# A change to a kernel

A Trainium2 kernel in raw Bass. Each change is traced through the code before it is run; then its result is given, and at the end why.

## The inputs

From the reference program:

~~~python
D_MODEL = 1024
BATCH = 1
SEQ = 256
DEPTH = 2
D_FF = 2816
RWKV_HEADS = 8
RWKV_HEAD_DIM = 64
RWKV_WIDTH = RWKV_HEADS * RWKV_HEAD_DIM
RWKV_DECAY_RANK = 32
RWKV_A_RANK = 32
RWKV_GATE_RANK = 96
MLSTM_HEADS = 4
MLSTM_HEAD_DIM = 128
MLSTM_WIDTH = MLSTM_HEADS * MLSTM_HEAD_DIM
MLSTM_CONV = 4
MLSTM_CHUNK = 128
RWKV_COLS = 3 * RWKV_WIDTH + RWKV_DECAY_RANK + RWKV_A_RANK + RWKV_GATE_RANK
MLSTM_COLS = 4 * MLSTM_WIDTH + 2 * MLSTM_HEADS
GATE_COLS = 2 * D_MODEL
N_IN = RWKV_COLS + MLSTM_COLS + GATE_COLS
RMS_EPS = 1e-6
RWKV_GN_EPS = 64e-5
MLSTM_NORM_EPS = 1e-5
L2_EPS = 1e-12
kernel_name = 'hybrid_rwkv7_mlstm_macaron_adaln'
~~~

The reference program's inputs, by name, type and shape:

~~~text
x: float32 [1, 256, 1024]
c: float32 [1, 1024]
ada_w: float32 [2, 1024, 9216]
ada_b: float32 [2, 9216]
norm_g: float32 [2, 3, 1024]
ffn_w_in: float32 [2, 2, 1024, 5632]
ffn_w_out: float32 [2, 2, 2816, 1024]
mix_w_in: float32 [2, 1024, 5800]
rwkv_mu: float32 [2, 1696]
rwkv_w0: float32 [2, 512]
rwkv_w_up: float32 [2, 32, 512]
rwkv_a0: float32 [2, 512]
rwkv_a_up: float32 [2, 32, 512]
rwkv_g_up: float32 [2, 96, 512]
rwkv_k_k: float32 [2, 512]
rwkv_k_a: float32 [2, 512]
rwkv_r_k: float32 [2, 8, 64]
rwkv_ln_g: float32 [2, 512]
rwkv_ln_b: float32 [2, 512]
mlstm_conv_w: float32 [2, 4, 1024]
mlstm_conv_b: float32 [2, 1024]
mlstm_gate_b: float32 [2, 8]
mlstm_ln_g: float32 [2, 512]
branch_w_rwkv: float32 [2, 512, 1024]
branch_w_mlstm: float32 [2, 512, 1024]
mix_w_out: float32 [2, 1024, 1024]
final_g: float32 [1024]
~~~

## The kernel

This version passes the check below. Parts that the changes do not touch are left out, as marked.

~~~python
from contextlib import ExitStack
import numpy as np
import concourse.bass as bass
from concourse import mybir
F32 = mybir.dt.float32
ALU = mybir.AluOpType
ACT = mybir.ActivationFunctionType
AXX = mybir.AxisListType.X
P = 128
D = 1024
KT = D // P
T = 256
# ... lines 13 to 23 left out
NH = 4
# ... lines 25 to 51 left out
USES = NC + N_MIX + NC
FFN_FILL, FFN_CELLS = [2] * PAIRS_FF + [1] * PAIRS_FF, [4] * PAIRS_FF + [2] * PAIRS_FF
FILL = FFN_FILL + [len(b) for b in PROJ] + [2] * KT + [1] * 4 + [1] * 4 + FFN_FILL
CELLS = FFN_CELLS + [3] * (N_PROJ + KT + 4) + [2] * 4 + FFN_CELLS
HELD_FROM, HELD_TO = NC + 4, U_BRANCH + 2
def ring_places():
    last, places, held, had = [-1] * RING_CELLS, [], [], []
# ... lines 59 to 62 left out
    for u in range(DEPTH * USES):
# ... lines 64 to 70 left out
        size = CELLS[u % USES]
# ... lines 72 to 82 left out
    i, at = PAIR_NAMES.index(label), 2 if buffers else 1
# ... lines 84 to 123 left out
    before, done = 0.0, []
# ... lines 125 to 147 left out
    def step(self, label=None, layer=None):
        self.count += 1
        if label is not None:
            key = (self.layer if layer is None else layer, label)
            assert key not in self.labels, key
            self.labels[key] = self.count
        return self.sem, 1
    def close(self):
        self.numbers[self.name] = self.labels
    def at(self, l, label):
        if self.known is None:
            return self.sem, 1
        return self.sem, self.known[(l, label)]
    def last(self, l=None):
        return self.sem, self.count
def trunk(nc, numbers, x_in, c_in, ada_w, ada_b, norm_g, ffn_w_in, ffn_w_out, mix_w_in, rwkv_mu, rwkv_w0,
          rwkv_w_up, rwkv_a0, rwkv_a_up, rwkv_g_up, rwkv_k_k, rwkv_k_a, rwkv_r_k, rwkv_ln_g, rwkv_ln_b,
          conv_w, conv_b, gate_b, mlstm_ln_g, branch_r, branch_m, w_out, final_g, out):
    with ExitStack() as ctx:
        def sb(name, shape):
            return ctx.enter_context(nc.sbuf_tensor(name, shape, F32))
        def sem(name):
            return ctx.enter_context(nc.semaphore(name))
        def view(flat, *shape):
            names = "abcd"[:len(shape)]
            return flat.rearrange("p (" + " ".join(names) + ") -> p " + " ".join(names),
                                  **dict(zip(names, shape)))
# ... lines 175 to 199 left out
        up_g = sb("up_g", [96, RW])
        ident = sb("ident", [P, P])
        ones = sb("ones", [P, T])
# ... lines 203 to 208 stand in the diff
        reset = sb("reset", [P, T])
        eps = sb("eps", [P, 4])
        raw = sb("raw", [P, 12, T + 1])
        raw_wa = sb("raw_wa", [100, T + 1])
        raw_g = sb("raw_g", [96, T + 1])
        low_wa = sb("low_wa", [64, T])
        low_g = sb("low_g", [96, T])
        y_both = sb("y_both", [P, 8, T])
        nle = sb("nle", [P, 8])
# ... lines 218 to 224 stand in the diff
        def carve(*shape):
            size = int(np.prod(shape))
            flat = arena[:, taken[0]:taken[0] + size]
            taken[0] += size
# ... lines 229 to 254 left out
        rows_m = carve(6, T)
        wk = carve(4, P)
        c_aug = carve(NH, 129)
        q_in = carve(4, P)
        prep = taken[0]
        v_aug = carve(TT, NH, 129)
        sig_o = carve(4, T)
        e_t = carve(8, P)
        qk = view(qk_flat, 8, T)
        taken[0] = prep
        sw, cum, aa, kk, kp, d_neg = (carve(2, T) for n in range(6))
# ... lines 266 to 291 left out
        ps = ctx.enter_context(nc.psum_tensor("ps", [P, 8, 512], F32))
        def quad(b):
            return view(ps[:, b, :], 4, P)
        def duo(b):
            return view(ps[:, b, :], 2, T)
# ... lines 297 to 318 left out
        PE = Steps("pe_done", numbers, sem("pe_done"))
        DV = Steps("dve_done", numbers, sem("dve_done"))
        AC = Steps("act_done", numbers, sem("act_done"))
        PO = Steps("pool_done", numbers, sem("pool_done"))
        def slot(l, use, size=SLOT):
# ... lines 324 to 372 left out
        def _(sp):
# ... lines 374 to 380 left out
            def ffn(l, half):
                win = ffn_w_in[l:l + 1, half, :, :].rearrange("a (k p) (g n) -> p (a k) g n", p=P, g=2)
                for p in range(PAIRS_FF):
                    use, col = up_use(half, p), 2 * P * p
                    room(l, use)
                    rows = slice(KT // 2 if l == half == p == 0 else 0, KT)
                    for g in range(2):
                        sp.dma_start(up_weights(l, half, p)[:, rows, g, :], win[:, rows, g, col:col + 2 * P])\
                          .then_inc(full_of(l, use), 16)
                for p in range(PAIRS_FF):
                    use, row = down_use(half, p), 2 * P * p
                    room(l, use)
                    sp.dma_start(view(slot(l, use, 2048), 2, D),
                                 ffn_w_out[l:l + 1, half, row:row + 2 * P, :].rearrange("a (c p) n -> p (a c) n", p=P))\
# ... lines 395 to 405 left out
            for l in range(DEPTH):
# ... lines 407 to 409 left out
                for b, pieces in enumerate(PROJ):
# ... lines 411 to 416 left out
                for ct in range(KT):
                    use = U_GATES + ct
                    room(l, use)
                    for n, col in enumerate((C_GR, C_GM)):
                        sp.dma_start(view(slot(l, use, 2048), 2, 8, P)[:, n],
                                     win[:, :, col + ct * P:col + ct * P + P]).then_inc(full_of(l, use), 16)
                for n in range(4):
                    use = U_BRANCH + n
                    cols = slice(n % 2 * 512, n % 2 * 512 + 512)
# ... lines 426 to 428 left out
                    sp.dma_start(view(slot(l, use, 2048), 4, 512),
                                 (branch_m, branch_r)[n // 2][ll, :, cols].rearrange("a (k p) n -> p (a k) n", p=P))\
# ... lines 431 to 445 left out
        def _(po):
            def fill(tile, value, label=None):
                if PO.last(None)[1]:
                    po.wait_ge(*PO.last(None))
                po.memset(tile, value).then_inc(*PO.step(label))
            def keep(tile, op, base, pattern, cm, other, label=None):
                po.wait_ge(*PO.last(None))
                po.affine_select(out=tile, in_=tile, compare_op=op, fill=other, base=base,
                                 pattern=pattern, channel_multiplier=cm).then_inc(*PO.step(label))
            for u in range(2):
                po.dma_start(ada_stage[:, u], first_rows(0, u)).then_inc(ada_full[u], 16)
            fill(ident[:, :], 0.0)
            keep(ident[:, :], ALU.not_equal, 0, [[-1, P]], 1, 1.0, "ident")
            fill(ones[:, :], 1.0, "ones")
            for n, value in enumerate((RMS_EPS, GN_EPS, ML_EPS, float(np.log(2.0 ** 8)))):
                fill(eps[:, n:n + 1], value, "eps" if n == 3 else None)
            fill(spread[:, :], 0.0)
            for q in range(4):
                keep(spread[:, :], ALU.not_equal, -32 * q, [[-1, 32]], 1, 1.0, "spread" if q == 3 else None)
            fill(rows_b[:, :], 0.0, "rows_b")
            fill(cols_m[:, :], 0.0)
            fill(raw[:, :, 0:1], 0.0)
            fill(raw_wa[:, 0:1], 0.0)
# ... lines 469 to 471 left out
            fill(headsum[:, :], 1.0)
            keep(headsum[:, 64:128], ALU.is_ge, -64, [[0, 64]], 1, 0.0)
            keep(headsum[:, 0:64], ALU.is_ge, 63, [[0, 64]], -1, 0.0)
# ... lines 475 to 480 stand in the diff
                v = view(tile, P // size, size)
                keep(v, ALU.is_ge, 0, [[-size, P // size], [0, size]], 1, 0.0)
                keep(v, ALU.is_ge, size - 1, [[size, P // size], [0, size]], -1, 0.0)
            def of_chunks(tile):
                for c in range(2):
                    po.wait_ge(*PO.last(None))
                    rows = slice(64 * c, 64 * c + 64)
                    po.tensor_copy(tile[rows, :], full[rows, rows]).then_inc(*PO.step())
            full = y_r[:, 0, 0:P]
            for n, (size, first) in enumerate(((16, 1), (64, 0), (64, 1), (64, 0))):
                fill(full, 1.0)
                keep(full, ALU.is_ge, -first, [[1, P]], -1, 0.0)
                diagonal_blocks(full, size)
                of_chunks(mask_t[:, n, :])
            for n, size in enumerate((16, 32, 64)):
                fill(full, 1.0)
                keep(full, ALU.is_ge, -1, [[-1, P]], 1, 0.0)
                diagonal_blocks(full, size)
                of_chunks(mask_n[:, n, :])
            for n in (2, 1):
                po.wait_ge(*PO.last(None))
                po.tensor_tensor(mask_n[:, n, :], mask_n[:, n, :], mask_n[:, n - 1, :], ALU.subtract)\
                  .then_inc(*PO.step("constants" if n == 1 else None))
            for l in range(DEPTH):
                for half in range(2):
                    for n, (layer, col) in enumerate(ada_blocks(l, half)):
                        for h in range(UNITS):
                            v = ADA_BEFORE[l, half] * UNITS + n * UNITS + h
                            po.wait_ge(ada_done, 4 * (v + 1) if v < 2 else 16 + 2 * (v - 1))
                            if v == 0:
                                po.wait_ge(*landed(0, up_use(0, 1)))
                            if half and n == 0:
                                po.wait_ge(*DV.at(l, "merge 3"))
                            po.dma_start(wide_stage(v), unit_rows(layer, col, h)).then_inc(ada_full[v % 2], 16)
            PO.close()
        @block.scalar
        def _(ac):
            def act(out_, in_, func, label=None, **kw):
                nc.scalar.activation(out_, in_, func, **kw).then_inc(*AC.step(label))
            def scaled_ahead(l, name):
                for k in range(KT):
                    if k % 2 == 0:
                        ac.wait_ge(*DV.at(l, f"x {name} {k // 2}"))
                    act(scaled[:, k, 0:T], x[:, k, :], ACT.Identity, f"scaled {name} {k}", scale=scale_c[:, k:k + 1])
# ... lines 525 to 527 left out
            def root(l, name):
                ac.wait_ge(*PE.at(l, f"sum {name}"))
                act(rs[:, :], ps[:, 6, 0:T], ACT.Ln, scale=1.0 / D, bias=eps[:, 0:1])
                ac.wait_ge(*AC.last())
                act(rs[:, :], rs[:, :], ACT.Exp, f"rs {name}", scale=-0.5)
            def modulated(l, name, tiles=(0, 1, 2, 4, 6)):
                for k in tiles:
                    ac.wait_ge(*DV.at(l, f"normed {name} {max(k, k // 2 * 2 + (k > 1))}"))
                    act(hT[:, k, :], hT[:, k, :], ACT.Identity, f"hT {name} {k}",
                        scale=scale_c[:, k:k + 1], bias=shift_c[:, k:k + 1])
# ... lines 538 to 541 left out
            def ffn(l, half, before):
                nc.scalar.preload_act_table(ACT.Silu)
                for s in range(STEPS):
# ... lines 545 to 568 left out
                    nc.scalar.activation(part[:, 0, :], ps[:, bank_x, 0:256], ACT.Copy).then_inc(x_copied, 1)
# ... lines 570 to 572 left out
                    nc.scalar.activation(part[:, 1, :], ps[:, bank_x, 0:256], ACT.Copy).then_inc(x_copied, 1)
                    ac.wait_ge(z_products, 2 * i + 1)
                    nc.scalar.activation(part[:, 2, :], ps[:, bank_z, 0:256], ACT.Copy).then_inc(z_copied, 1)
                    ac.wait_ge(x_products, 3 * i + 3)
                    nc.scalar.activation(part[:, 3, :], ps[:, bank_x, 0:256], ACT.Copy).then_inc(x_copied, 1)
                gates_of(l, half, PAIRS_FF - 1)
                ac.wait_ge(*PE.at(l, f"P1 {half}"))
                act(quarters[:, 0, :, 0, :], quad(0), ACT.Copy, f"P1 {half}")
# ... lines 581 to 583 left out
            def params_of(l, first=0, end=N_PARAM_DMAS):
                def rows(src):
                    return src.rearrange("a (r p) -> (a r) p", p=P)
                ll = slice(l, l + 1)
                params = (
                    (rows_a[R_ADA:R_ADA + 72, :], rows(ada_b[ll, :])),
                    (rows_a[R_NORM:R_NORM + 24, :], norm_g[ll, :, :].rearrange("a n (r p) -> (a n r) p", p=P)),
                    (rows_b[RB_MU:RB_MU + 12, :], rows(rwkv_mu[ll, 0:C_WA])),
                    (rows_b[RB_MUWA:RB_MUWA + 1, 0:64], rwkv_mu[ll, C_WA:C_G]),
                    (rows_b[RB_MUG:RB_MUG + 1, 0:96], rwkv_mu[ll, C_G:C_Q]),
                    (rows_b[RB_W0:RB_W0 + 4, :], rows(rwkv_w0[ll, :])),
                    (rows_b[RB_A0:RB_A0 + 4, :], rows(rwkv_a0[ll, :])),
                    (rows_b[RB_KK:RB_KK + 4, :], rows(rwkv_k_k[ll, :])),
                    (rows_b[RB_KA:RB_KA + 4, :], rows(rwkv_k_a[ll, :])),
                    (rows_b[RB_RK:RB_RK + 4, :], rwkv_r_k[ll, :, :].rearrange("a (r h) n -> (a r) (h n)", h=2)),
                    (rows_b[RB_LNG:RB_LNG + 4, :], rows(rwkv_ln_g[ll, :])),
                    (rows_b[RB_LNB:RB_LNB + 4, :], rows(rwkv_ln_b[ll, :])),
                    (rows_b[RB_CW:RB_CW + 32, :], conv_w[ll, :, :].rearrange("a w (r p) -> (a w r) p", p=P)),
                    (rows_b[RB_CB:RB_CB + 8, :], rows(conv_b[ll, :])),
                    (rows_b[RB_MLG:RB_MLG + 4, :], rows(mlstm_ln_g[ll, :])),
# ... lines 604 to 612 left out
            for t in range(TT):
                for n in range(2):
                    ac.wait_ge(*PE.at(None, f"x turned {t} {n}"))
                    act(x[:, 4 * n:4 * n + 4, t * P:t * P + P], quad(2 * t + n), ACT.Copy, f"x {t} {n}")
# ... lines 617 to 621 left out
            for n in range(2):
                ac.wait_ge(*PE.at(None, f"row {n}"))
                act(xn[0:1, n, 0:BLOCK], ps[0:1, n, :], ACT.Copy, f"row {n}")
                ac.wait_ge(*DV.at(None, f"factors {n}"))
                modulated(None, "start", ((0, 1, 2), (4, 6))[n])
            ac.wait_ge(*PO.at(None, "rows_b"))
            for l in range(DEPTH):
                AC.layer = l
                ffn(l, 0, (l - 1, "half 1") if l else (None, "start"))
                ac.wait_ge(*PO.at(None, "constants"))
# ... lines 632 to 634 left out
                def raw_tiles(first, bank, label):
                    ac.wait_ge(*PE.at(l, label))
                    act(raw[:, first:first + 2, 1:T + 1], duo(bank), ACT.Copy, label)
                def conv_tiles(first, bank, label):
                    ac.wait_ge(*PE.at(l, label))
                    act(conv_in[:, first:first + 2, 3:T + 3], duo(bank), ACT.Copy, label)
                def first_of(label):
# ... lines 642 to 645 left out
                    act(parts_of(label)[1], ps[:, bank, 0:P], ACT.Copy, f"{label} first")
                def gates(place):
                    for s in gate_steps(place):
                        if s % 16 == 15:
                            ct = s // 16
                            ac.wait_ge(*PE.at(l, f"gates {ct}"))
                            act(branch_gates[:, ct], duo(GATE_BANK[ct]), ACT.Sigmoid, f"gates {ct}")
                def sigmoids(g):
                    ac.wait_ge(*PE.at(l, f"up w {g}"))
                    ac.wait_ge(*PE.at(l, f"up {g}"))
                    for n, (dst, rows) in enumerate(((sw, RB_W0), (aa, RB_A0))):
                        for q in range(2):
                            p = 2 * g + q
                            act(dst[:, q, :], duo(6 + n)[:, q, :], ACT.Sigmoid, f"sigmoids {g}" if n and q else None,
                                bias=par_b[:, rows + p:rows + p + 1])
                    for q in range(2):
# ... lines 662 to 664 left out
                        act(kk[:, q, :], raw[:, 4 + p, 1:T + 1], ACT.Square, f"kk squared {g}" if q else None,
                            scale=par_b[:, RB_KK + p:RB_KK + p + 1])
                def decays(g):
                    ac.wait_ge(*DV.at(l, f"cum {g}"))
                    act(d_neg[:, :, :], cum[:, :, :], ACT.Exp, scale=DECAY)
                    act(sw[:, :, :], sw[:, :, :], ACT.Exp, scale=-DECAY)
                    act(pend[:, g, :], nle[:, :], ACT.Exp)
                    ac.wait_ge(*AC.last())
                    act(cum[:, :, :], cum[:, :, :], ACT.Exp, f"decays {g}", scale=-DECAY)
                    ac.wait_ge(*DV.at(l, f"kk floor {g}"))
                    act(kk[:, :, :], kk[:, :, :], ACT.Ln, scale=2.0 ** 16)
                    ac.wait_ge(*AC.last())
                    act(kk[:, :, :], kk[:, :, :], ACT.Exp, f"kk norm {g}", scale=-0.5, bias=eps[:, 3:4])
                ac.wait_ge(*PE.at(l, "low rank"))
                act(raw_wa[:, 1:T + 1], ps[0:100, 1, 0:256], ACT.Identity, "low rank w",
                    bias=par_b[0:100, RB_BI:RB_BI + 1])
                act(raw_g[:, 1:T + 1], ps[0:96, 1, 256:512], ACT.Copy, "low rank")
                ac.wait_ge(*PE.at(l, "k 0"))
# ... lines 683 to 692 stand in the diff
                act(R[:, fa, :], R[:, fa, :], ACT.Exp, scale=-1.0)
                ac.wait_ge(*AC.last(l))
                act(R[:, fa, :], R[:, fa, :], ACT.Ln, "ln f", bias=1.0)
                first_of("k 1")
                ac.wait_ge(*DV.at(l, "m rows"))
                act(R[:, en, :], R[:, en, :], ACT.Exp, scale=-1.0)
                act(R[:, wi, 0:P], R[:, c_, 0:P], ACT.Exp, bias=tiny[:, 1:2])
                act(R[:, wi, P:T], R[:, m_, P:T], ACT.Exp, "m exps", scale=-1.0, bias=tiny[:, 2:3])
# ... lines 701 to 716 left out
                act(e_t[:, :, :], e_t[:, :, :], ACT.Exp, "e")
                ac.wait_ge(*DV.at(l, "convolved"))
                act(qk[:, :, :], qk[:, :, :], ACT.Silu, "qk ready")
                ac.wait_ge(*PE.at(l, "o 0"))
                act(sig_o[:, 0:2, :], duo(0), ACT.Sigmoid, "o 0")
                ac.wait_ge(*PE.at(l, "k turned"))
                for h in range(NH):
                    act(wk[:, h, :], quad(6)[:, h, :], ACT.Copy, "wk" if h == 3 else None,
                        scale=cols_m[:, 16 + h:17 + h])
                for b in range(2):
                    ac.wait_ge(*PE.at(l, f"state {b}"))
                    act(c_aug[:, 2 * b:2 * b + 2, :], duo(4 + b)[:, :, 0:129], ACT.Copy, f"state {b}")
                ac.wait_ge(*PE.at(l, "o 1"))
                act(sig_o[:, 2:4, :], duo(1), ACT.Sigmoid, "o 1")
                first_of("gates 0")
                ac.wait_ge(*DV.at(l, "m variance"))
                act(stat[:, 1, 0:8], stat[:, 1, 0:8], ACT.Sqrt, "m deviation", scale=1.0 / P, bias=eps[:, 2:3])
# ... lines 734 to 739 left out
                for g in range(2):
# ... lines 741 to 743 left out
                    for name, dst, bank in (("v", v_tm, 0), ("a", az, 2), ("b", b_tm, 1), ("k", k_tm, 3)):
                        ac.wait_ge(*PE.at(l, f"turned {name} {g}"))
                        if name == "a":
                            act(az[:, :, 0:64], view(ps[:, bank, :], 8, 64), ACT.Copy, f"turned a {g}")
                        else:
                            act(dst[:, :, :, :], view(ps[:, bank, :], 2, 2, P), ACT.Copy, f"turned {name} {g}")
                    gates(f"masks {g} b")
                    def copy(label, dst, bank):
                        for n in range(2):
                            four = slice(4 * n, 4 * n + 4)
                            ac.wait_ge(*PE.at(l, f"{label} {g} {n}"))
                            act(dst[:, four, :], view(ps[:, 3 * n + bank, 0:256], 4, 64), ACT.Copy, f"{label} {g} {n}")
# ... lines 756 to 761 left out
                    act(az[:, :, 64:128], view(ps[:, 1, :], 8, 64), ACT.Copy, f"z0 {g}")
                    gates(f"inverse {g} b")
                    copy("g32", p2, 1)
                    if g:
                        ac.wait_ge(*DV.at(l, "r 0 variance"))
                        act(stat[:, 1, 0:8], stat[:, 1, 0:8], ACT.Sqrt, "r 0 deviation", scale=1.0 / 64,
# ... lines 768 to 771 left out
                    for n in range(2):
                        ac.wait_ge(*PE.at(l, f"uz {g} {n}"))
                        act(uz[:, 4 * n:4 * n + 4, :], quad(3 * n), ACT.Copy, f"uz {g} {n}")
                    ac.wait_ge(*PE.at(l, f"h {g}"))
                    h_c = h_s.rearrange("p (q c) n -> p c q n", q=2)
                    act(h_c[:, 0::2], view(ps[:, 4, 0:256], 2, 2, 64), ACT.Copy)
                    act(h_c[:, 1], view(ps[:, 5, 0:128], 2, 64), ACT.Copy, f"h {g}")
# ... lines 779 to 782 left out
                act(stat[:, 1, 0:8], stat[:, 1, 0:8], ACT.Sqrt, "r 1 deviation", scale=1.0 / 64, bias=eps[:, 1:2])
                gates("tail")
                for p in range(3):
# ... lines 786 to 788 left out
                    act(out_parts[:, 7, :], ps[:, 2 * p, 0:P], ACT.Copy, f"out first {p}")
# ... lines 790 to 805 left out
            act(rstd[:, :], ps[:, 0, 0:TT], ACT.Sqrt, "root", scale=1.0 / D, bias=eps[:, 0:1])
            ac.wait_ge(*DV.at("end", "rstd"))
            for t in range(TT):
                ac.wait_ge(*PE.at("end", f"x turned {t} 1"))
                act(xn[:, t, 512:1024], ps[:, END_BANKS[2 * t + 1], :], ACT.Identity, f"out {t} 1", scale=rstd[:, t:t + 1])
            AC.close()
        @block.vector
        def _(dv):
            V = nc.vector
            def link(l, ins, label=None):
                ins.then_inc(*DV.step(label))
                dv.wait_ge(*DV.last(l))
            def free(ins, label=None):
                ins.then_inc(*DV.step(label))
# ... lines 820 to 995 left out
            def token_sums(l, name):
                dv.wait_ge(*PO.at(None, "constants"))
# ... lines 998 to 1135 left out
            for l in range(DEPTH):
# ... lines 1137 to 1142 left out
                dv.wait_ge(*PO.at(None, "constants"))
# ... lines 1144 to 1167 left out
                def pair(label, dst):
# ... lines 1169 to 1177 left out
                    link(l, V.tensor_tensor(sums[:, 1:3, :], sums[:, 0:1, :].broadcast_to([P, 2, P]),
# ... lines 1179 to 1203 left out
                        shift(raw[:, i, 1:T + 1], raw[:, i, 0:T], par_b[:, RB_MU + i:RB_MU + i + 1],
                              raw[:, i, 1:T + 1], f"shifted {i}", shift_tmp[:, i % 2, :])
                def gate_rows():
                    dv.wait_ge(*AC.at(l, "ln f"))
# ... lines 1208 to 1221 stand in the diff
                def prep_first(g):
                    pair = slice(2 * g, 2 * g + 2)
                    bonus = sets[g][3][:, 0]
# ... lines 1225 to 1238 left out
                    for q in range(2):
                        p = 2 * g + q
                        free(V.scalar_tensor_tensor(bonus[:, q, :], raw[:, p, 1:T + 1], par_b[:, RB_RK + p:RB_RK + p + 1],
                                                    kp[:, q, :], ALU.mult, ALU.mult),
                             f"bonus weights {g}" if q else None)
                    dv.wait_ge(*PE.at(l, f"kk norm {g}"))
                    free(V.tensor_scalar(kk[:, :, :], duo(4), L2_EPS * L2_EPS, None, ALU.max), f"kk floor {g}")
                def prep_last(g):
                    ar, bt, kt, hats = sets[g]
                    pair = slice(2 * g, 2 * g + 2)
                    r_, k_, v_ = (raw[:, 4 * n + 2 * g:4 * n + 2 * g + 2, 1:T + 1] for n in range(3))
                    dv.wait_ge(*PE.at(l, f"bonus {g}"))
                    free(V.tensor_tensor(y_r[:, pair, :], duo(5), v_, ALU.mult), f"bonus {g}")
                    dv.wait_ge(*AC.at(l, f"kk norm {g}"))
                    for q in range(2):
                        p = 2 * g + q
                        free(V.scalar_tensor_tensor(kk[:, q, :], k_[:, q, :], par_b[:, RB_KK + p:RB_KK + p + 1],
                                                    kk[:, q, :], ALU.mult, ALU.mult))
                    dv.wait_ge(*DV.last(l))
                    link(l, V.tensor_tensor(aa[:, :, :], kk[:, :, :], aa[:, :, :], ALU.mult))
# ... lines 1259 to 1262 left out
                    chunk_end = pend[:, g, :].unsqueeze(2).broadcast_to([P, 8, 64])
                    free(V.tensor_tensor(bt[:, :, :], aa[:, :, :], d_neg[:, :, :], ALU.mult))
                    link(l, V.tensor_tensor(kt[:, :, :], kp[:, :, :], d_neg[:, :, :], ALU.mult))
                    free(V.scalar_tensor_tensor(ar[:, :, :, 0, :], by_tile(kk), -1.0, by_tile(sw), ALU.mult, ALU.mult))
# ... lines 1267 to 1269 left out
                def convolved(first, label=None):
                    if label is not None:
                        dv.wait_ge(*AC.at(l, label))
                    for i in (first, first + 1):
# ... lines 1274 to 1276 left out
                                                par_b[:, RB_CB + i:RB_CB + i + 1], ALU.mult, ALU.add))
                        for w in range(3):
                            link(l, V.scalar_tensor_tensor(qk[:, i, :], conv_in[:, i, w:w + T], tap(w), qk[:, i, :],
                                                           ALU.mult, ALU.add),
# ... lines 1281 to 1287 stand in the diff
                dv.wait_ge(*AC.at(l, "low rank"))
                shift(raw_wa[0:64, 1:T + 1], raw_wa[0:64, 0:T], par_b[0:64, RB_MUWA:RB_MUWA + 1], low_wa[:, :], None,
                      shift_tmp[0:64, 0, :])
                shift(raw_g[:, 1:T + 1], raw_g[:, 0:T], par_b[0:96, RB_MUG:RB_MUG + 1], low_g[:, :],
# ... lines 1292 to 1306 left out
                pair_sums("mk 1")
                conv_pair("mk 0", 4)
                prep_last(1)
                conv_pair("mk 1", 6)
# ... lines 1311 to 1321 stand in the diff
                free(V.memset(v_aug[:, :, :, 128:129], 1.0))
                for t in range(TT):
                    dv.wait_ge(*PE.at(l, f"mv {t}"))
                    free(V.tensor_copy(v_aug[:, t, :, 0:128], quad(2 + t)), f"mv {t}")
                dv.wait_ge(*AC.at(l, "e"))
                scale = float(P) ** -0.5
                for c in range(2):
                    dv.wait_ge(*PE.at(l, f"scores {c}"))
                    free(V.scalar_tensor_tensor(e_t[:, 4 * c:4 * c + 4, :], quad(4 + c), scale,
                                                e_t[:, 4 * c:4 * c + 4, :], ALU.mult, ALU.mult), f"weights {c}")
                dv.wait_ge(*PE.at(l, "inter spread"))
                free(V.scalar_tensor_tensor(q_in[:, :, :], quad(7), scale, qk[:, 0:4, P:T], ALU.mult, ALU.mult),
                     "q_in")
                pair_sums("gates 0")
                pair_sums("gates 1")
                dv.wait_ge(*PE.at(l, "num"))
                num = ps[:, 4:8, :].rearrange("p a (b c) -> p (a b) c", b=2)
                den, size = stat[:, 3, 0:8], stat[:, 2, 0:8]
                link(l, V.tensor_copy(den, num[:, :, 128:129].rearrange("p a b -> p (a b)")))
                link(l, V.scalar_tensor_tensor(size, den, -1.0, den, ALU.mult, ALU.max))
                link(l, V.tensor_tensor(size, size, cols_m[:, 8:16], ALU.max))
                link(l, V.reciprocal(stat[:, 2, 0:8], stat[:, 2, 0:8]))
                ym4 = yn_m.rearrange("p a (b c) -> p a b c", b=4)
                for c in range(2):
                    free(V.tensor_tensor(ym4[:, c], num[:, 4 * c:4 * c + 4, 0:128],
                                         stat[:, 2, 4 * c:4 * c + 4].unsqueeze(2).broadcast_to([P, 4, P]),
                                         ALU.mult), "num read" if c else None)
                dv.wait_ge(*DV.last(l))
# ... lines 1350 to 1353 left out
                for h in range(NH):
# ... lines 1355 to 1357 left out
                    free(V.scalar_tensor_tensor(y_m[:, h, :], duo(4 + h // 2)[:, h % 2, :],
# ... lines 1359 to 1361 left out
                for g in range(2):
# ... lines 1363 to 1367 left out
                    for q in range(2):
                        dv.wait_ge(*PE.at(l, f"m_t {g} {q}"))
                        for h in range(2):
                            free(V.tensor_tensor(m_t[:, 4 * q + h:4 * q + h + 3:2], view(ps[:, 2 * h + q, :], 2, 4, 64),
                                                 mask_t[:, :, :].unsqueeze(1).broadcast_to([P, 2, 4, 64]), ALU.mult),
                                 f"m_t {g} {2 * h + q}")
                    dv.wait_ge(*PE.at(l, f"m_n {g}"))
                    for m in range(3):
                        free(V.tensor_tensor(m_n[:, m].rearrange("p (e h) n -> p h e n", h=2),
                                             ps[:, 4:6, 0:256].rearrange("p h (e n) -> p h e n", n=64),
                                             mask_n[:, m, :].unsqueeze(1).unsqueeze(1).broadcast_to([P, 2, 4, 64]),
                                             ALU.mult), f"m_n {g} {m}")
                        if m == 0:
                            dv.wait_ge(*DV.at(l, f"m_t {g} 3"))
                            free(V.tensor_tensor(xt[:, :, :], m_t[:, :, 0, :],
                                                 ident2[:, :].unsqueeze(1).broadcast_to([P, 8, 64]), ALU.add),
# ... lines 1384 to 1404 left out
                    for size, label in ((32, "xt 8"), (64, "xt 32")):
                        for n in range(2):
                            grow(label, n)
                            dv.wait_ge(*DV.last(l))
                            flipped(f"x{size}", n, p2t, xt)
# ... lines 1410 to 1415 left out
                    free(V.tensor_tensor(view(diag.rearrange("p a b -> p (a b)"), 2, 2, 64),
                                         ident2[:, :].unsqueeze(1).unsqueeze(1).broadcast_to([P, 2, 2, 64]),
                                         view(pend[:, g, :], 2, 4)[:, :, 1:3].unsqueeze(3).broadcast_to([P, 2, 2, 64]),
# ... lines 1419 to 1440 left out
                for p in range(4):
                    scratch = y_tmp[:, p % 2, :]
                    dv.wait_ge(*PE.at(l, f"y turned {p // 2}"))
                    link(l, V.tensor_scalar(scratch, duo(2 * (p // 2))[:, p % 2, :], par_b[:, RB_LNG + p:RB_LNG + p + 1],
# ... lines 1445 to 1523 left out
        def _(pe):
            def mm(out_, lhsT, rhs, start=True, stop=True, **kw):
                return nc.tensor.matmul(out_, lhsT, rhs, start=start, stop=stop, **kw)
            def turn(out_, in_):
                n = in_.shape[0]
                return nc.tensor.transpose(out_, in_, ident[0:n, 0:n])
# ... lines 1530 to 1565 left out
            def ffn(l, half, name, before):
# ... lines 1567 to 1620 left out
                def last_sums():
# ... lines 1622 to 1630 left out
                    if half and l + 1 == DEPTH:
                        pe.wait_ge(g_full, 16)
                        turn(ps[:, 7, 128:136], rows_c[:, :]).then_inc(*PE.step("final column"))
# ... lines 1634 to 1680 left out
            pe.wait_ge(*PO.at(None, "ident"))
            turn(ps[:, 4, 0:8], rows_c[:, :]).then_inc(*PE.step("c columns"))
            pe.wait_ge(x_full, 16)
            pe.wait_ge(*PO.at(None, "spread"))
# ... lines 1685 to 1698 left out
            def row_columns(n, at):
                pe.wait_ge(*AC.at(None, f"row {n}"))
# ... lines 1701 to 1714 left out
            ada_row(0, 0, KT).then_inc(*PE.step("row 0"))
# ... lines 1716 to 1722 left out
            ada_row(1, 0, ROW_TILES).then_inc(*PE.step("row 1"))
# ... lines 1724 to 1730 left out
            for l in range(DEPTH):
                PE.layer = l
                ffn(l, 0, "half 0", (l - 1, "half 1") if l else (None, "start"))
                pe.wait_ge(*PO.at(None, "constants"))
# ... lines 1735 to 1739 left out
                def product(out_, w, cols, tokens=None, after=False):
                    for k in range(KT):
                        if after:
                            hT_ready(l, "half 0", k)
                        if tokens is None:
                            last = mm(out_, w[:, k, cols], hT[:, k, :], start=(k == 0), stop=(k == KT - 1))
                        else:
                            last = mm(out_, hT[:, k, tokens], w[:, k, cols], start=(k == 0), stop=(k == KT - 1))
# ... lines 1748 to 1751 left out
                def tile(bank, n, w, at, rows=P, label=None, after=False):
                    last = product(ps[0:rows, bank, n * 256:n * 256 + 256], w, slice(at, at + rows), after=after)
# ... lines 1754 to 1787 left out
                def gates(place):
                    for s in gate_steps(place):
# ... lines 1790 to 1796 left out
                        last = mm(duo(GATE_BANK[ct])[:, half, :], w[:, k, :], hT[:, k, :], start=(k == 0),
# ... lines 1798 to 1804 left out
                def r_up(g):
                    for q in range(2):
                        p = 2 * g + q
                        for n, rows in enumerate((slice(0, 32), slice(32, 64))):
                            last = mm(duo(6 + n)[:, q, :], up_wa[rows, p * P:p * P + P], low_wa[rows, :])
# ... lines 1810 to 1812 left out
                def kk_norm(g):
                    pe.wait_ge(*AC.at(l, f"kk squared {g}"))
                    mm(ps[:, 4, :], headsum[:, :], kk.rearrange("p q n -> p (q n)")).then_inc(*PE.step(f"kk norm {g}"))
                def bonus(g):
                    pe.wait_ge(*DV.at(l, f"bonus weights {g}"))
# ... lines 1818 to 1826 stand in the diff
                      lambda k: w[:, k, 2 * P:3 * P]).then_inc(*PE.step("proj 0"))
                owed[0] = True
                w = block_of(1)
                tile(1, 0, w, 0, rows=100, after=True)
                tile(1, 1, w, 128, rows=96, label="low rank")
                tile(0, 1, w, 224, label="k 0")
# ... lines 1833 to 1840 stand in the diff
                tile(0, 0, w, 256)
                owed[0] = True
                pe.wait_ge(*AC.at(l, "tanh"))
                pe.wait_ge(*DV.at(l, "low rank shifted"))
# ... lines 1845 to 1855 left out
                bonus(0)
# ... lines 1857 to 1869 left out
                pe.wait_ge(*DV.at(l, "kk floor 0"))
# ... lines 1871 to 1874 left out
                pe.wait_ge(*DV.at(l, "bonus 0"))
                bonus(1)
# ... lines 1877 to 1881 left out
                def values(half, at, *tiles):
                    for t in tiles:
                        last = product(ps[:, 2 + t, half * 256:half * 256 + 256], w, slice(at, at + 256),
                                       slice(t * P, t * P + P))
                        if half:
                            last.then_inc(*PE.step(f"mv {t}"))
                values(0, 128, 0, 1)
# ... lines 1889 to 1902 stand in the diff
                tile(0, 0, w, 256)
                owed[0] = True
                w = block_of(9)
                tile(0, 1, w, 0, label="o 0")
                pe.wait_ge(*AC.at(l, "qk ready"))
                pe.wait_ge(*DV.at(l, "e args"))
                pe.wait_ge(*DV.at(l, "kk floor 1"))
                for c in range(2):
                    for h in range(NH):
                        last = mm(quad(4 + c)[:, h, :], qk[:, 4 + h, c * P:c * P + P], qk[:, h, c * P:c * P + P])
                    last.then_inc(*PE.step(f"scores {c}"))
                for h in range(NH):
                    last = turn(quad(6)[:, h, :], qk[:, 4 + h, 0:P])
                last.then_inc(*PE.step("k turned"))
                for h in range(NH):
                    last = mm(quad(7)[:, h, :], head_rows(h), R[:, wi, P:T])
                last.then_inc(*PE.step("inter spread"))
                tile(1, 0, w, 128)
                pe.wait_ge(*AC.at(l, "wk"))
                pe.wait_ge(*DV.at(l, "mv 0"))
                for h in range(NH):
                    if h % 2 == 0:
                        pe.wait_ge(*DV.at(l, f"weights {h // 2}"))
                    last = mm(duo(4 + h // 2)[:, h % 2, 0:129], wk[:, h, :], v_aug[:, 0, h, :])
# ... lines 1927 to 1933 left out
                for i in range(8):
                    c, h = divmod(i, NH)
                    dst = ps[:, 4 + i // 2, (i % 2) * 256:(i % 2) * 256 + 129]
                    last = mm(dst, e_t[:, i, :], v_aug[:, c, h, :], stop=(c == 0))
# ... lines 1938 to 1946 left out
                chunks = [slice(64 * c, 64 * c + 64) for c in range(2)]
                def turned_heads():
                    pe.wait_ge(*DV.at(l, "m normed"))
                    for h in range(NH):
                        for c in range(2):
                            last = turn(duo(4 + h // 2)[:, h % 2, c * P:c * P + P], yn_m[:, c, h * P:h * P + P])
                        if h % 2:
                            last.then_inc(*PE.step(f"y_m {h // 2}"))
                for g in range(2):
                    ar, bt, kt, hats = sets[g]
                    heads = [(q, t, h, slice(64 * h, 64 * h + 64)) for q in range(2) for t in range(TT)
                             for h in range(2)]
                    def tokens(t, c=None):
                        return slice(t * P, t * P + P) if c is None else slice(t * P + 64 * c, t * P + 64 * c + 64)
                    def turned(name, bank, source):
                        pe.wait_ge(*DV.at(l, f"m_t {g} {bank}"))
                        for n in range(4):
                            last = turn(ps[:, bank, n * P:n * P + P], source(n // 2, n % 2))
# ... lines 1965 to 1972 left out
                    for q in range(2):
                        for t in range(TT):
                            for n, src in enumerate((bt, kt)):
                                for h in range(2):
                                    for c in range(2):
                                        hh = slice(64 * h, 64 * h + 64)
# ... lines 1979 to 2223 left out
~~~

## The check

Each version is built for the chip and then run in the instruction-level simulator with its race detector on. The run must end, and the outputs must be finite and agree with the reference within bounds. A version can fail by a data race, a semaphore race, a deadlock, NaN or inf, wrong values, a read of memory that it has not written, or a refusal by the build. The simulator fills memory that was never written with NaN and refuses most reads of bytes that still belong to an earlier tile.

## Change 1, to the kernel above

~~~diff
--- before.py
+++ after.py
@@ -203,6 +203,7 @@
         headsum = sb("headsum", [P, P])
         spread = sb("spread", [P, 32])
         ident2 = sb("ident2", [P, 64])
+        quarters_of = sb("quarters_of", [P, P])
         mask_t = sb("mask_t", [P, 4, 64])
         mask_n = sb("mask_n", [P, 3, 64])
         neg_mask = sb("neg_mask", [P, P])
@@ -218,7 +219,7 @@
         pend = sb("pend", [P, 2, 8])
         stat = sb("stat", [P, 4, 16])
         cols_m = sb("cols_m", [P, 20])
-        tiny = sb("tiny", [4, 4])
+        tiny = sb("tiny", [P, 4])
         arena = sb("arena", [P, 16128])
         taken = [0]
         t_sums = view(y_both[:, :, :].rearrange("p a b -> p (a b)"), 4, 4, P)
@@ -475,6 +476,9 @@
             fill(ident2[:, :], 0.0)
             keep(ident2[:, :], ALU.not_equal, 0, [[-1, 64]], 1, 1.0)
             keep(ident2[:, :], ALU.not_equal, -64, [[-1, 64]], 1, 1.0)
+            po.wait_ge(*PO.last(None))
+            po.tensor_tensor(view(quarters_of[:, :], NH, 32), ident[:, 64:68].unsqueeze(2).broadcast_to([P, NH, 32]),
+                             ident[:, 96:100].unsqueeze(2).broadcast_to([P, NH, 32]), ALU.add).then_inc(*PO.step())
             fill(neg_mask[:, :], 0.0)
             keep(neg_mask[:, :], ALU.is_ge, 0, [[1, P]], -1, NEG)
             def diagonal_blocks(tile, size):
@@ -683,10 +687,10 @@
                 act(raw[:, 5, 1:T + 1], duo(0)[:, 1, :], ACT.Copy, "k 0")
                 c_, nm, wi, lf, en, m_ = range(6)
                 li, fp, fa = c_, nm, wi
-                R = rows_m[0:4]
+                R = rows_m
                 ac.wait_ge(*PE.at(l, "i f"))
-                act(R[:, li, :], ps[0:4, 5, 0:256], ACT.Copy)
-                act(R[:, fp, :], ps[0:4, 4, 0:256], ACT.Copy, "i f")
+                act(R[:, li, :], ps[:, 5, 0:256], ACT.Copy)
+                act(R[:, fp, :], ps[:, 4, 0:256], ACT.Copy, "i f")
                 ac.wait_ge(*AC.last(l))
                 act(R[:, fa, :], R[:, fp, :], ACT.Abs)
                 ac.wait_ge(*AC.last(l))
@@ -1208,14 +1212,14 @@
                     link(l, V.scalar_tensor_tensor(R[:, lf, :], R[:, fp, :], 0.0, R[:, fa, :], ALU.min, ALU.subtract))
                     for c in range(2):
                         w = slice(c * P, c * P + P)
-                        link(l, V.tensor_tensor_scan(R[:, en, w], ones[0:4, w], R[:, lf, w], 0.0, ALU.mult, ALU.add))
+                        link(l, V.tensor_tensor_scan(R[:, en, w], ones[:, w], R[:, lf, w], 0.0, ALU.mult, ALU.add))
                     link(l, V.tensor_tensor(R[:, c_, :], R[:, li, :], R[:, en, :], ALU.subtract))
-                    link(l, V.tensor_tensor_scan(R[:, m_, 0:P], ones[0:4, 0:P], R[:, c_, 0:P], -3e38,
+                    link(l, V.tensor_tensor_scan(R[:, m_, 0:P], ones[:, 0:P], R[:, c_, 0:P], -3e38,
                                                  ALU.mult, ALU.max))
                     free(V.tensor_scalar(tiny[:, 1:2], R[:, m_, P - 1:P], -1.0, None, ALU.mult))
                     link(l, V.tensor_tensor(tiny[:, 0:1], R[:, m_, P - 1:P], R[:, en, P - 1:P], ALU.add))
                     free(V.tensor_copy(tiny[:, 2:3], tiny[:, 0:1]))
-                    link(l, V.tensor_tensor_scan(R[:, m_, P:T], ones[0:4, 0:P], R[:, c_, P:T], tiny[:, 0:1],
+                    link(l, V.tensor_tensor_scan(R[:, m_, P:T], ones[:, 0:P], R[:, c_, P:T], tiny[:, 0:1],
                                                  ALU.mult, ALU.max))
                     free(V.tensor_scalar(R[:, nm, :], R[:, m_, :], -1.0, None, ALU.mult))
                     link(l, V.tensor_tensor(R[:, en, :], R[:, en, :], R[:, m_, :], ALU.add), "m rows")
@@ -1281,7 +1285,7 @@
                                  "convolved" if i == 7 and w == 2 else None)
                 c_, nm, wi, lf, en, m_ = range(6)
                 li, fp, fa = c_, nm, wi
-                R = rows_m[0:4]
+                R = rows_m
                 shifted(0)
                 in_token_sums()
                 pair_sums("k 1")
@@ -1311,11 +1315,12 @@
                 convolved(2)
                 convolved(4)
                 dv.wait_ge(*PE.at(l, "m columns"))
-                link(l, V.tensor_copy(cols_m[:, :], ps[:, 5, 0:20]), "cols_m")
+                free(V.tensor_copy(view(cols_m[:, 0:16], 4, 4), view(ps[:, 4:8, :].rearrange("p a b -> p (a b)"), 4, 16, 32)[:, :, 12:16, 0]))
+                link(l, V.tensor_copy(cols_m[:, 16:20], view(quad(4)[:, 2, :], 4, 32)[:, :, 0]), "cols_m")
                 for c in range(2):
                     for h in range(NH):
                         free(V.scalar_tensor_tensor(
-                            e_t[:, 4 * c + h, :], duo(6 + h // 2)[:, h % 2, c * P:c * P + P],
+                            e_t[:, 4 * c + h, :], ps[:, 4 + h, c * P:c * P + P],
                             cols_m[:, 4 * c + h:4 * c + h + 1], neg_mask[:, :], ALU.add, ALU.min),
                             "e args" if c == 1 and h == 3 else None)
                 convolved(6)
@@ -1818,9 +1823,9 @@
                     mm(ps[:, 5, :], headsum[:, :], sets[g][3][:, 0].rearrange("p q n -> p (q n)"))\
                         .then_inc(*PE.step(f"bonus {g}"))
                 c_, nm, wi, lf, en, m_ = range(6)
-                R = rows_m[0:4]
+                R = rows_m
                 def head_rows(h):
-                    return ident[0:4, h:h + 1].broadcast_to([4, P])
+                    return ident[:, 32 * h:32 * h + 1].broadcast_to([P, P])
                 sets = layer_sets[l]
                 w = block_of(0)
                 ahead(l, "half 0", lambda k: w[:, k, 0:P], lambda k: w[:, k, P:2 * P],
@@ -1833,8 +1838,9 @@
                 owed[0] = True
                 pe.wait_ge(*AC.at(l, "low rank w"))
                 pe.wait_ge(*DV.at(l, "proj 0"))
-                mm(ps[0:4, 5, 0:256], ident[64:68, 64:68], raw_wa[64:68, 1:T + 1])
-                mm(ps[0:4, 4, 0:256], ident[96:100, 96:100], raw_wa[96:100, 1:T + 1]).then_inc(*PE.step("i f"))
+                for bank, rows in ((5, slice(64, 68)), (4, slice(96, 100))):
+                    last = mm(ps[:, bank, 0:256], quarters_of[rows, :], raw_wa[rows, 1:T + 1])
+                last.then_inc(*PE.step("i f"))
                 pair("k 1")
                 w = block_of(2)
                 pe.wait_ge(*AC.at(l, "k 0"))
@@ -1889,14 +1895,16 @@
                 owed[0] = True
                 pe.wait_ge(*AC.at(l, "sigmoids 1"))
                 pe.wait_ge(*DV.at(l, "m rows"))
+                pe.wait_ge(*DV.at(l, "kk floor 1"))
+                pe.wait_ge(*DV.at(l, "bonus 1"))
                 for h in range(NH):
-                    last = mm(duo(6 + h // 2)[:, h % 2, :], head_rows(h), R[:, nm, :])
+                    rows = slice(32 * h, 32 * h + 32)
+                    mm(ps[:, 4 + h, 0:T], spread[rows, 0:1].broadcast_to([32, P]), R[rows, nm, :])
                 w = block_of(8)
                 values(1, 0, 0)
                 pe.wait_ge(*AC.at(l, "m exps"))
-                pe.wait_ge(*DV.at(l, "bonus 1"))
                 for n, (row, c) in enumerate(((c_, 0), (c_, 1), (en, 0), (en, 1), (wi, 0))):
-                    last = mm(ps[:, 5, 4 * n:4 * n + 4], R[:, row, c * P:c * P + P], ident[0:4, 0:4])
+                    last = turn(quad(4 + n % 4)[:, 3 - n // 4, :], R[:, row, c * P:c * P + P])
                 last.then_inc(*PE.step("m columns"))
                 values(1, 0, 1)
                 pe.wait_ge(*DV.at(l, "mk 1"))
~~~

### Trace

1. Hunks in order.
- New SBUF tensor `quarters_of` [128, 128].
- `tiny` grows from [4, 4] to [128, 4].
- Pool builds `quarters_of` from `ident[:, 64:68]` and `ident[:, 96:100]`, one more PO step.
- Scalar: `R` becomes all 128 partitions of `rows_m`; the copies read `ps[:, 5, 0:256]` and `ps[:, 4, 0:256]`.
- Vector `gate_rows`: the scans take `ones[:, ...]`.
- Vector: `R = rows_m`.
- Vector: `cols_m` is filled by two strided PSUM copies; `e_t` reads `ps[:, 4 + h, ...]`.
- PE: `R`, and `head_rows(h)` becomes `ident[:, 32h]` broadcast to [128, 128].
- PE "i f": two K=4 matmuls with `quarters_of[rows, :]` into banks 5 and 4.
- PE: waits on "kk floor 1" and "bonus 1" stand before the `nm` matmuls, now K=32 row tiles into banks 4 to 7; "m columns" becomes five transposes into banks 4 to 7.

2. Space. `quarters_of` adds 512 bytes per partition. `tiny` keeps 16 bytes per partition, and `rows_m` is already carved over 128 partitions. Most allocations are left out, so no total can be formed.

3. `quarters_of`. Column 32j + i equals `ident[p, 64+j] + ident[p, 96+j]`, so rows 64+j and 96+j hold ones in columns 32j to 32j+31. Both inputs are SBUF from partition 0. `po.wait_ge(*PO.last(None))` precedes it and covers "ident"; the next `fill` waits on `PO.last`, so "constants" covers it. PE has `pe.wait_ge(*PO.at(None, "constants"))` before the mixer, which orders the first read.

4. "i f". `quarters_of[64:68, :]` is [4, 128] and `raw_wa[64:68, 1:T+1]` is [4, 256], both from partition 64; the second pair starts at 96. Output partition 32j + i receives head j's row, so all 128 partitions of columns 0:256 are written. The two row tiles write different banks, 5 and 4. `raw_wa[0:100]` is covered by "low rank w". Scalar reads both banks after `ac.wait_ge(*PE.at(l, "i f"))`.

5. `gate_rows`. Slots `li` and `fp` are written on 128 partitions, then `fa`, `lf`, `en`, `c_`, `m_`, `nm` follow on 128, each quadrant holding 32 copies of one head. `ones` is [128, 256]. `tiny[:, 0:3]` is written on all partitions before "m rows", where Scalar uses it as bias. The replicas repeat finite values. Whether `rows_m` shares arena bytes with another live tensor depends on lines 229 to 254, which are left out.

6. `nm` matmuls. The four `keep` calls on `spread` set ones where p − 32q − i = 0, so `spread[32h, 0]` = 1 and the other 31 rows of that slice are 0. For h = 0: rows 0:32, bank 4; h = 2: rows 64:96, bank 6; h = 3: rows 96:128, bank 7. Each output is `R[32h, nm, :]` on 128 partitions, columns 0:256. Four row tiles, four banks: they do not meet each other. `e_t` reads `ps[:, 4+h, 128c:128c+128]`, the same data as before.

7. Earlier readers of banks 4 to 7. Bank 4: `kk floor 1` reads `duo(4)`, now waited. Bank 5: `bonus 1` reads `duo(5)`, now waited; the removed wait was moved earlier, not lost. Banks 6 and 7: `sigmoids` reads `duo(6 + n)`, and "sigmoids 1" labels the last of those reads. Any other user of banks 4 to 7 in lines 1845 to 1881 is left out. On the printed lines these readers are ordered.

8. Transposes. n = 0..3 gives `quad(4+n)[:, 3, :]`, columns 384:512 of banks 4 to 7; n = 4 gives `quad(4)[:, 2, :]`, columns 256:384 of bank 4. None overlaps columns 0:256. Does a transpose with its start flag destroy the `nm` result? The Trainium skill, "PSUM — Partial Sum Buffer", states that `first_mm` clears the written-bits of the bank but not its data, and nothing accumulates onto these columns. Inputs `c_`, `en`, `wi` are covered by "m rows" and "m exps".

9. Do the transposes collide with the `nm` row tiles in the same banks? The same page warns that writes from different row tiles into one bank at once need software ordering. Between them stand `values(1, 0, 0)`, eight full-array matmuls into bank 2, and a wait on Scalar, not on PE. The Trainium skill, "TensorE: Matmul & The Clock Gate", states that matmuls start and end in program order and that a weight load overlaps running matmuls only in a different row group. The eight matmuls and the transposes span all rows, so no concurrent row-tile pair forms by that statement. The neighbours before the loop, `values(0, 128, 0, 1)`, write banks 2 and 3. The page does not promise a drain between them, so a small risk stays.

10. `cols_m`. The view of banks 4 to 7 is 2048 elements as [4, 16, 32]. Index [a, 12:16, 0] is columns 384, 416, 448, 480 of bank 4 + a, which hold `R[32j, row, token]`: head j. So `cols_m[:, 4n + j]` is row n, head j, the old layout `ps[:, 5, 4n:4n+4]`: 0:8 is `c_`, 8:16 is `en`. The second copy reads columns 256, 288, 320, 352 of bank 4, `wi` chunk 0, into 16:20. Every element read was written by a transpose. The step of 512 elements stays inside the 4096-element row of `ps`.

11. Ordering of the copies. The first is `free`, the second `link`. `link` waits on `DV.last`, the count including the free copy, so both are complete before `cols_m[:, 4c+h]` is read as a pointer scalar. "cols_m" labels the later count, so a wait on it would cover both. "m columns" increments on the last transpose and, by the order in step 9, covers the unlabelled `nm` matmuls.

12. Bank sharing while Vector reads 4 to 7. PE runs `values(1, 0, 1)` into bank 3, `tile(0, ...)` into bank 0, then `pe.wait_ge(*DV.at(l, "e args"))` before `scores` (banks 4, 5), "k turned" (6) and "inter spread" (7). "e args" is the last of these reads. Scalar's reads of banks 4, 5, 6 come after those PE steps; its lines 701 to 716 are left out.

13. "inter spread". `head_rows(h)` picks partition 32h of `R[:, wi, P:T]`, K = 128, both operands from partition 0. The zero weights multiply written, finite replicas, and the result equals head h's row.

14. Weighing. No printed line shows an unwritten read, an index mismatch, an unmet wait or an illegal operand; labels are recounted by `Steps`. The possible faults, in order: a bank conflict on banks 4 to 7 between row-tile matmuls, transposes or a reader in left-out lines; then space or arena aliasing. The riskiest new access is the `nm` write into banks 4 and 5, closed by the waits on "kk floor 1" and "bonus 1". The version is expected to pass.

Verdict before the run: it passes the check (chance of passing: 66 in 100).

### Result

The version passed the check. It also gave the right result on a Trainium2 chip.

## Why change 1 passed

A near version failed with a data race:

~~~text
PsumBankConflict: PSUM bank conflict (core 0): PE WRITE(ps) and the earlier PE WRITE(ps) both use PSUM bank 6, partitions 0-31, and nothing orders them: the earlier instruction is PE instruction #1222 and engine PE is only synchronized with PE instructions through #1176. PSUM collision: two Tensor Engine matmuls from different row tiles (stationary operands at SBUF partitions 0 and 32, tiling mode 32x128) write the same PSUM bank quadrant (partitions 0-127 and 0-127) without ordering. The PE array runs different row tiles of one tiling mode concurrently; on trn2 this is NRT error 1004 (PSUM_COLLISION) at 4 or more fp32 columns per matmul and silently wrong sums at 1-2 columns.
[cut]
~~~

From that version to this one (the hunks that bear on the fault; 2 others are left out):

~~~diff
--- before.py
+++ after.py
@@ -1316,10 +1316,11 @@
                 convolved(4)
                 dv.wait_ge(*PE.at(l, "m columns"))
-                link(l, V.tensor_copy(cols_m[:, :], view(ps[:, 4:6, :].rearrange("p a b -> p (a b)"), 32, 32)[:, 12:32, 0]), "cols_m")
+                free(V.tensor_copy(view(cols_m[:, 0:16], 4, 4), view(ps[:, 4:8, :].rearrange("p a b -> p (a b)"), 4, 16, 32)[:, :, 12:16, 0]))
+                link(l, V.tensor_copy(cols_m[:, 16:20], view(quad(4)[:, 2, :], 4, 32)[:, :, 0]), "cols_m")
                 for c in range(2):
                     for h in range(NH):
                         free(V.scalar_tensor_tensor(
-                            e_t[:, 4 * c + h, :], duo(6 + h // 2)[:, h % 2, c * P:c * P + P],
-                            cols_m[:, 4 + 4 * c + h:5 + 4 * c + h], neg_mask[:, :], ALU.add, ALU.min),
+                            e_t[:, 4 * c + h, :], ps[:, 4 + h, c * P:c * P + P],
+                            cols_m[:, 4 * c + h:4 * c + h + 1], neg_mask[:, :], ALU.add, ALU.min),
                             "e args" if c == 1 and h == 3 else None)
                 convolved(6)
@@ -1824,7 +1825,6 @@
                 c_, nm, wi, lf, en, m_ = range(6)
                 R = rows_m
-                def head_rows(out_, h, row, cols):
-                    rows = slice(32 * h, 32 * h + 32)
-                    return mm(out_, spread[rows, 0:1].broadcast_to([32, P]), R[rows, row, cols])
+                def head_rows(h):
+                    return ident[:, 32 * h:32 * h + 1].broadcast_to([P, P])
                 sets = layer_sets[l]
                 w = block_of(0)
@@ -1896,13 +1896,14 @@
                 pe.wait_ge(*AC.at(l, "sigmoids 1"))
                 pe.wait_ge(*DV.at(l, "m rows"))
-                for h in (0, 2, 1, 3):
-                    head_rows(duo(6 + h // 2)[:, h % 2, :], h, nm, slice(0, T))
+                pe.wait_ge(*DV.at(l, "kk floor 1"))
+                pe.wait_ge(*DV.at(l, "bonus 1"))
+                for h in range(NH):
+                    rows = slice(32 * h, 32 * h + 32)
+                    mm(ps[:, 4 + h, 0:T], spread[rows, 0:1].broadcast_to([32, P]), R[rows, nm, :])
                 w = block_of(8)
                 values(1, 0, 0)
                 pe.wait_ge(*AC.at(l, "m exps"))
-                pe.wait_ge(*DV.at(l, "bonus 1"))
-                pe.wait_ge(*DV.at(l, "kk floor 1"))
-                for n, (row, c) in enumerate(((wi, 0), (c_, 0), (c_, 1), (en, 0), (en, 1))):
-                    last = turn(quad(4 + (n + 3) // 4)[:, (n + 3) % 4, :], R[:, row, c * P:c * P + P])
+                for n, (row, c) in enumerate(((c_, 0), (c_, 1), (en, 0), (en, 1), (wi, 0))):
+                    last = turn(quad(4 + n % 4)[:, 3 - n // 4, :], R[:, row, c * P:c * P + P])
                 last.then_inc(*PE.step("m columns"))
                 values(1, 0, 1)
@@ -1923,5 +1924,5 @@
                 last.then_inc(*PE.step("k turned"))
                 for h in range(NH):
-                    last = head_rows(quad(7)[:, h, :], h, wi, slice(P, T))
+                    last = mm(quad(7)[:, h, :], head_rows(h), R[:, wi, P:T])
                 last.then_inc(*PE.step("inter spread"))
                 tile(1, 0, w, 128)
~~~

The exposed place is the `nm` loop, which issues four K=32 matmuls back to back with stationary operands at partitions 0, 32, 64 and 96. The rule is in the Trainium skill, "PSUM — Partial Sum Buffer": different row tiles must not write one bank at once, and software has to order them. The message states the same rule.

The near version wrote `head_rows(duo(6 + h // 2)[:, h % 2, :], h, nm, slice(0, T))` for h in (0, 2, 1, 3). Heads 0 and 1 both go to bank 6 from partitions 0 and 32, the bank and partitions the message names, so these two are likely the pair. Head 2's matmul between them ordered nothing. The kernel before the change wrote the same `duo` regions, but every operand started at partition 0, a single row tile.

`mm(ps[:, 4 + h, 0:T], ...)` gives each row tile its own bank, 4 to 7. The waits on "kk floor 1" and "bonus 1" now precede the loop, so Vector's reads of banks 4 and 5 finish first.

"inter spread" writes all four heads into bank 7. The near version used row tiles there too, likely a second conflict (not run past the first). Here `head_rows(h)` is a [128, 128] operand from partition 0.

The trace in hindsight. Step 6 decided it: "Four row tiles, four banks: they do not meet each other." Step 14 ranked the waits for banks 4 and 5 as the closing lines, while the near version shows the one-bank-per-head layout is what prevents the reported conflict. Step 13 noted K = 128 from partition 0 for "inter spread" but did not say that this is what lets its four writes share bank 7. The pass and the chip result settle step 9's doubt about the transposes following the row tiles, and the space and aliasing doubts. Steps 2, 5, 7 and 12 rested partly on left-out lines.

To carry over. When matmuls are changed to K=32 slices starting at different partitions, list the PSUM bank of each one.
